# A change to a kernel

A Trainium2 kernel in raw Bass. Each change is traced through the code before it is run; then its result is given, and at the end why.

## The inputs

From the reference program:

~~~python
D_MODEL = 1024
BATCH = 1
SEQ = 256
DEPTH = 2
N_MIXERS = 2
N_A_LAYERS = (DEPTH + 1) // 2
N_B_LAYERS = DEPTH // 2
GLA_HEADS = 4
GLA_DK = (D_MODEL // 2) // GLA_HEADS
GLA_DV = D_MODEL // GLA_HEADS
GLA_GATE_RANK = 16
GLA_GATE_NORM = 16.0
GLA_CHUNK = 64
GLA_QK = GLA_HEADS * GLA_DK
GLA_V = GLA_HEADS * GLA_DV
GLA_IN = 2 * GLA_QK + 2 * GLA_V + 2 * GLA_GATE_RANK
DIFF_HEADS = 8
DIFF_DH = D_MODEL // DIFF_HEADS // 2
DIFF_QK = DIFF_HEADS * 2 * DIFF_DH
DIFF_V = DIFF_HEADS * 2 * DIFF_DH
DIFF_IN = 2 * DIFF_QK + DIFF_V
Q_BLOCK = 128
REL_BUCKETS = 32
REL_MAX_DIST = 128
D_FF = 2816
EPS = 1e-6
DEPTH_2 = 1
CTX_LEN = 256
GRID_W = 64
ATT_HEADS = 8
ATT_KV_HEADS = 2
ATT_GROUP = ATT_HEADS // ATT_KV_HEADS
ATT_HEAD_DIM = 64
WINDOW = 128
ATT_BLOCK = 128
ROPE_BASE = 10000.0
ROPE_AXIS_DIM = ATT_HEAD_DIM // 2
ML_HEADS = 4
ML_V_DIM = 128
ML_QK_DIM = 64
ML_CHUNK = 64
ML_CONV = 3
ATT_WIDTH = ATT_HEADS * ATT_HEAD_DIM
ATT_KV_WIDTH = ATT_KV_HEADS * ATT_HEAD_DIM
def setup_inputs(seed=0):
    out = dict(first_inputs(seed))
    for name, value in second_inputs(seed + 1).items():
        if name != "x":
            out[name + "_2"] = value
    return out
def setup_inputs(seed=0):
    import zlib
    import numpy as np
    out = dict(_drawn_inputs(seed))
    spreads = {}
    factors = {'gla_o_norm_g': 4.17,
     'diff_qk_norm_g': 4.176,
     'diff_subln_g': 6.499,
     'g_pre_mix_2': 5.955,
     'attn_sink_2': 8.0,
     'g_mlstm_out_2': 36.857,
     'g_post_mix_2': 18.347,
     'g_pre_ffn_2': 10.892,
     'g_post_ffn_2': 19.326}
    for name, (base, spread) in spreads.items():
        noise = np.random.default_rng([zlib.crc32(name.encode()), seed]).standard_normal(out[name].shape)
        drawn = base * np.exp(spread * noise) if base else spread * noise
        out[name] = __import__('jax').numpy.asarray(drawn.astype(out[name].dtype))
    for name, factor in factors.items():
        out[name] = (out[name] * factor).astype(out[name].dtype)
    return out
~~~

## The kernel

This version passes the check below. Parts that the changes do not touch are left out, as marked.

~~~python
from contextlib import ExitStack
import numpy as np
import concourse.bass as bass
from concourse import mybir
F32 = mybir.dt.float32
F32R = mybir.dt.float32r
U8 = mybir.dt.uint8
ALU = mybir.AluOpType
ACT = mybir.ActivationFunctionType
AX = mybir.AxisListType
P = 128
S = 256
D = 1024
KT = D // P
TT = S // P
FF = 2816
EPS = 1e-6
UC = 256
# ... lines 19 to 40 left out
def build_blocks(nc, A, C, out, stages=ALL_STAGES, scratch=None):
# ... lines 42 to 51 left out
    with ctx:
        def sb(name, shape, dt=F32):
            return ctx.enter_context(nc.sbuf_tensor(name, shape, dt))
        sems = {}
        def sem(name):
            if name not in sems:
                sems[name] = ctx.enter_context(nc.semaphore(name))
            return sems[name]
# ... lines 60 to 94 left out
        bank = [ctx.enter_context(nc.psum_tensor(f"bank{n}", [P, 512], F32)) for n in range(4)]
# ... lines 96 to 107 left out
        def split_hi(eng, u):
# ... lines 109 to 112 left out
            eng.activation(w_hi[:, slot, :], w_raw[:, slot, :], ACT.Copy).then_inc(sem("unit_hi"), 1)
        def split_lo(eng, u):
            slot = u % RING
            eng.wait_ge(sem("unit_hi"), u + 1)
            eng.tensor_tensor(w_lo[:, slot, :], w_raw[:, slot, :], w_hi[:, slot, :].bitcast(F32),
                              ALU.subtract).then_inc(sem("unit_split"), 1)
# ... lines 119 to 125 left out
        def split_next_lo(eng, name):
            if next_stage(name):
                split_lo(eng, base[next_stage(name)])
# ... lines 129 to 184 left out
        def norm_place(k):
            return bank[k // 2][:, (k % 2) * S:(k % 2 + 1) * S]
        def norm_vector(dve, n, h0, tok, g, mod=None, x=None, c0=0, unit=None):
            for t in range(TT):
                if t == 1 and unit is not None:
                    split_lo(dve, unit)
# ... lines 191 to 215 left out
        def norm_squares(eng, x, name=None, c0=0):
# ... lines 217 to 221 left out
        def norm_scalar(eng, n, h0, tok, g, mod=None):
            m = mods_before(n)
            for k in range(KT):
                if mod is None:
                    if k % 2 == 0:
                        eng.wait_ge(sem("norm_transposed"), 4 * n + k // 2 + 1)
                    eng.activation(h_hi[:, k, tok:tok + S], norm_place(k), ACT.Copy, scale=g(k))\
                        .then_inc(sem("h_hi_ready"), 1)
                else:
                    eng.wait_ge(sem("h_full_ready"), m * KT + k + 1)
                    eng.activation(h_hi[:, k, tok:tok + S], h_full[:, k, :], ACT.Copy)\
# ... lines 233 to 242 left out
        def keep_warm(pe, count):
            for _ in range(count):
                pe.matmul(bank[3][:, 0:P], ident[:, :], ident[:, :], start=True, stop=True)
# ... lines 246 to 256 left out
        GATE, UP, DOWN = bank[0], bank[1], acc
# ... lines 258 to 301 left out
        def ffn_scalar(eng, name):
            steps = index_ffn[name] * NI
            stage_norm_scalar(eng, name)
            for i in range(NI):
# ... lines 306 to 320 left out
                eng.activation(act_pair(name, i)[0], act_tiles, ACT.Copy).then_inc(sem("act_hi_ready"), 1)
# ... lines 322 to 330 left out
        def ffn_vector(eng, name):
            steps = index_ffn[name] * NI
            stage_norm_vector(eng, name)
            for i in range(NI):
                split_lo(eng, ffn_unit(name, i + 1, "gate") if i < NI - 1 else ffn_unit(name, i, "down"))
# ... lines 336 to 340 left out
                if i < NI - 1:
                    split_lo(eng, ffn_unit(name, i + 1, "up"))
# ... lines 343 to 345 left out
                if i < NI - 1:
                    split_lo(eng, ffn_unit(name, i, "down"))
                if ada_units(name, i):
                    ada_vector(eng, name, i)
                for j in range(ada_units(name, i + 1)):
                    split_lo(eng, ffn_unit(name, i + 1, "ada") + j)
# ... lines 352 to 439 left out
        def gla_scalar(eng, name):
            u = base[name]
            stage_norm_scalar(eng, name)
            def unit(n):
                if n + 3 < N_GLA_IN + 4:
                    split_hi(eng, u + n + 3)
                eng.wait_ge(sem("unit_used"), gla_unit_done(n))
                b = bank[n % 2]
                if n == 0:
                    eng.activation(gla_lr[0:32, :], b[96:128, 0:S], ACT.Copy).then_inc(sem("gla_copied"), 1)
                elif n < 5:
                    dst = (gla_q if n < 3 else gla_k)[:, 2 * ((n - 1) % 2):2 * ((n - 1) % 2) + 2, :]
                    eng.activation(dst.rearrange("p h t -> p (h t)"), b[:, :], ACT.Copy,
                                   scale=(GDK ** -0.5 if n < 3 else 1.0)).then_inc(sem("gla_copied"), 1)
                else:
                    dst = gla_g if n < 9 else gla_v
                    c = ((n - 5) % 4) * UC
                    eng.activation(dst[:, :, c:c + UC], b[:, :].rearrange("p (t c) -> p t c", t=TT),
                                   ACT.Silu if n < 9 else ACT.Copy).then_inc(sem("gla_copied"), 1)
            split_hi(eng, u + 2)
            unit(0)
            unit(1)
# ... lines 462 to 467 left out
            unit(2)
# ... lines 469 to 474 left out
            unit(3)
            unit(4)
# ... lines 477 to 484 left out
            for s in range(1, GLA_STEPS, 2):
                for n in range(s + 1, min(s + 3, GLA_STEPS)):
                    decay(n)
                unit(5 + s // 2)
# ... lines 489 to 495 left out
        def gla_vector(eng, name):
# ... lines 497 to 505 left out
            split_lo(eng, u + 2)
            split_lo(eng, u + 3)
# ... lines 508 to 514 left out
            split_lo(eng, u + 4)
            split_lo(eng, u + 5)
# ... lines 517 to 526 left out
            split_lo(eng, u + 6)
# ... lines 528 to 531 left out
            split_lo(eng, u + 7)
# ... lines 533 to 546 left out
            for t in range(TT):
                eng.tensor_copy(gla_s[:, t, t, :], bank[2 + t][:, :]).then_inc(sem("gla_kept"), 1)
            for s in range(GLA_STEPS):
# ... lines 550 to 563 left out
                if s % 2:
                    split_lo(eng, u + 8 + s // 2)
# ... lines 566 to 578 left out
            split_lo(eng, u + N_GLA_IN + 3)
# ... lines 580 to 626 left out
        def mixer_transpose(pe, name, src, ready):
            ready()
            for b in range(4):
                for k in range(2):
                    for t in range(TT):
                        kk = 2 * b + k
                        last = pe.transpose(bank[b][:, k * S + t * P:k * S + (t + 1) * P],
                                            src[:, t, kk * P:(kk + 1) * P], ident[:, :])
                last.then_inc(sem("mixer_transposed"), 1)
        def mixer_split_scalar(eng, name, scale_of=None):
            h0 = h_ready_before(name) + (16 if name == "mix" else 8)
            for b in range(4):
                eng.wait_ge(sem("mixer_transposed"), 4 * mixers_before(name) + b + 1)
                scale = scale_of(b) if scale_of else 1.0
                eng.activation(h_hi[:, 2 * b:2 * b + 2, S:2 * S], bank[b][:, :].rearrange("p (k t) -> p k t", k=2),
                               ACT.Copy, scale=scale).then_inc(sem("h_hi_ready"), 2)
        def mixer_split_vector(eng, name, scale_of=None):
            h0 = h_ready_before(name) + (16 if name == "mix" else 8)
            for b in range(4):
                eng.wait_ge(sem("h_hi_ready"), h0 + 2 * b + 2)
                scale = scale_of(b) if scale_of else 1.0
                eng.scalar_tensor_tensor(h_lo[:, 2 * b:2 * b + 2, S:2 * S],
                                         bank[b][:, :].rearrange("p (k t) -> p k t", k=2), scale,
# ... lines 650 to 657 left out
        def gla_tensor(pe, name):
# ... lines 659 to 661 left out
            def unit(n):
                if n >= 2:
                    pe.wait_ge(sem("gla_copied"), n - 1)
                b = bank[n % 2]
                if n == 0:
                    last = transposed_columns(pe, u, [b[:, 0:S]], S, S, h_wait=h0)
                elif n < 5:
                    last = transposed_columns(pe, u + n, [b[:, 0:S], b[:, S:2 * S]], S, S)
                else:
                    last = natural_columns(pe, u + n, [b[:, 0:UC], b[:, UC:2 * UC]], S)
                last.then_inc(sem("unit_used"), 1)
            unit(0)
            unit(1)
            pe.wait_ge(sem("gla_copied"), 1)
            pe.wait_ge(sem("small_loaded"), small_value())
            for z in range(8):
                d, h = z // 4, z % 4
                last = pe.matmul(acc_bank[z // 2][:, (z % 2) * S:(z % 2 + 1) * S],
                                 gla_w2[0:32, d, h * GDK:(h + 1) * GDK], gla_lr[0:32, :], start=True, stop=True)
                if z % 2:
                    last.then_inc(sem("gla_logits"), 1)
            for n in range(2, 5):
                unit(n)
            pe.wait_ge(sem("gla_copied"), 5)
            for t in range(TT):
                for h in range(GH):
                    c = slice(t * P, (t + 1) * P)
                    last = pe.matmul(bank[2 + t][:, h * P:(h + 1) * P], gla_k[:, h, c], gla_q[:, h, c],
                                     start=True, stop=True)
            last.then_inc(sem("gla_own"), 1)
            pe.wait_ge(sem("gla_min"), 8)
            for s in range(GLA_STEPS):
                m, backwards, _, _ = gla_level(s)
                pe.wait_ge(sem("gla_weighted"), s + 1)
                if s >= 2:
                    pe.wait_ge(sem("gla_kept"), 2 * s)
                w = gla_u[:, s % 2, :].rearrange("p (h t i) -> p h t i", h=GH, t=TT)
                if m < P:
                    pairs = [(0, 0), (1, 1)]
                else:
                    pairs = [(1, 0)] if backwards else [(0, 1)]
                for n, (j, i) in enumerate(pairs):
                    for h in range(GH):
                        last = pe.matmul(acc_bank[2 * (s % 2) + n][:, h * P:(h + 1) * P], w[:, h, j, :], w[:, h, i, :],
                                         start=True, stop=True)
                last.then_inc(sem("gla_scores"), 1)
                if s % 2:
                    unit(5 + s // 2)
            pe.wait_ge(sem("gla_copied"), N_GLA_IN)
            pe.wait_ge(sem("gla_kept"), 2 * GLA_STEPS + 2)
            for i in range(TT):
                for h in range(GH):
                    for j in range(TT):
                        last = pe.matmul(acc[:, i, h * GDV:(h + 1) * GDV], gla_s[:, j, i, h * P:(h + 1) * P],
                                         gla_v[:, j, h * GDV:(h + 1) * GDV], start=j == 0, stop=j == 1)
                last.then_inc(sem("gla_out"), 1)
            mixer_transpose(pe, name, gla_o, lambda: pe.wait_ge(sem("gla_normed"), 2 * GH))
            mixer_project(pe, name, u + N_GLA_IN)
        N_DIFF_IN = 12
        STRIP_COPIES = 16
        diff_e = region(0, 2, 2, 2 * S)
        diff_qkv = region(2048, N_DIFF_IN, TT, UC)
        diff_p = region(2048, 2, 2 * S)
        diff_pt = region(3072, 2, 2 * S)
        diff_o = region(4096, TT, D)
        diff_sq = region(8192, 8 * TT * UC)
        diff_q = region(8192, DH, S)
        diff_k = region(10240, DH, S)
        diff_osq = region(8192, TT * D)
        diff_bias = region(12288, DH, TT, S)
        diff_lv = region(16384, 4, DDH)
        diff_dot = region(16640, 2)
        diff_neg_lam = region(16642, 1)
        diff_qg = region(16643, 1)
        diff_og = region(16644, 1)
        diff_max = region(16648, DH, 4)
        diff_sum = region(16680, DH, 4)
        diff_inv = region(16712, DH, 4)
        diff_junk = region(16768, 2, DDH)
        bucket_in = region(12930, 2 * S)
        table_in = region(13442, DH)
        strip_out = region(17920, 2 * S)
        def diff_sync(sp, name):
            u = base[name]
            w = A["diff_w_in"][0].rearrange("(k p) c -> p k c", p=P)
            for j in range(N_DIFF_IN):
                load_unit(sp, u + j, w[:, :, j * UC:(j + 1) * UC])
            wo = A["diff_w_out"][0].rearrange("(n k p) c -> p n k c", p=P, k=2)
            for n in range(4):
                load_unit(sp, u + N_DIFF_IN + n, wo[:, n])
        def diff_scalar(eng, name):
            u = base[name]
            stage_norm_scalar(eng, name)
            split_hi(eng, u + 2)
# ... lines 756 to 771 stand in the diff
                eng.wait_ge(sem("diff_transposed"), hp + 1)
                eng.wait_ge(sem("diff_gains"), 2)
                eng.activation(diff_q[:, 2 * hp:2 * hp + 2, :].rearrange("p h t -> p (h t)"), acc_bank[hp], ACT.Copy,
                               scale=diff_qg[:, :]).then_inc(sem("diff_q_ready"), 1)
            def exps(h):
                eng.wait_ge(sem("diff_max_ready"), h + 1)
                for n in range(4):
                    c, t = n // 2, n % 2
                    e = diff_e[:, h % 2, c, t * S:(t + 1) * S]
                    eng.activation(e, e, ACT.Exp, bias=diff_max[:, h, n:n + 1], accum_out=diff_sum[:, h, n:n + 1])\
                        .then_inc(sem("diff_exps"), 1)
            exps(0)
            for h in range(DH):
                if h + 1 < DH:
                    exps(h + 1)
                eng.wait_ge(sem("diff_p_transposed"), h + 1)
# ... lines 788 to 793 stand in the diff
                    .then_inc(sem("diff_o_squared"), 1)
            mixer_split_scalar(eng, name, lambda b: diff_og[:, :])
            split_hi(eng, u + N_DIFF_IN + 3)
            split_next_hi(eng, name)
        def flat_qkv():
            return diff_qkv[:, :, :, :].rearrange("p a t c -> p (a t c)")
        def diff_vector(eng, name):
            u = base[name]
            stage_norm_vector(eng, name)
            split_lo(eng, u + 2)
            eng.wait_ge(sem("diff_loaded"), 16)
            for n in range(2):
                eng.scalar_tensor_tensor(diff_junk[:, n, :], diff_lv[:, 2 * n, :], 1.0, diff_lv[:, 2 * n + 1, :], ALU.mult,
                                         ALU.mult, accum_out=diff_dot[:, n:n + 1]).then_inc(sem("diff_dots"), 1)
            eng.tensor_scalar(diff_qg[:, :], cols[:, COL_QG:COL_QG + 1], DDH ** -0.5, None, ALU.mult)\
# ... lines 809 to 815 stand in the diff
                eng.wait_ge(sem("diff_squared"), t + 1)
                c = slice(t * 4 * TT * UC, (t + 1) * 4 * TT * UC)
# ... lines 818 to 829 stand in the diff
            for hp in range(4):
                eng.wait_ge(sem("diff_transposed"), 5 + hp)
                eng.tensor_scalar(diff_k[:, 2 * hp:2 * hp + 2, :].rearrange("p h t -> p (h t)"), bank[hp][:, :],
                                  cols[:, COL_KG:COL_KG + 1], None, ALU.mult).then_inc(sem("diff_k_ready"), 1)
            eng.wait_ge(sem("bias_loaded"), 16 * TT * P // STRIP_COPIES)
            def logits(h):
                eng.wait_ge(sem("diff_scores"), h + 1)
                for n in range(4):
                    c, t = n // 2, n % 2
                    eng.tensor_tensor_reduce(out=diff_e[:, h % 2, c, t * S:(t + 1) * S],
                                             in0=acc_bank[2 * (h % 2) + c][:, t * S:(t + 1) * S],
                                             in1=diff_bias[:, h, t, :], scale=1.0, scalar=-3.0e38, op0=ALU.add,
                                             op1=ALU.max, accum_out=diff_max[:, h, n:n + 1])\
                        .then_inc(sem("diff_maxed"), 1)
                eng.wait_ge(sem("diff_maxed"), 4 * h + 4)
                eng.tensor_scalar(diff_max[:, h, :], diff_max[:, h, :], -1.0, None, ALU.mult)\
                    .then_inc(sem("diff_max_ready"), 1)
            def combine(h):
                eng.wait_ge(sem("diff_exps"), 4 * h + 4)
                eng.reciprocal(diff_inv[:, h, :], diff_sum[:, h, :]).then_inc(sem("diff_inv_ready"), 1)
                eng.wait_ge(sem("diff_inv_ready"), h + 1)
                if h == 0:
                    eng.wait_ge(sem("diff_lam"), 1)
                eng.tensor_scalar(diff_inv[:, h, 2:4], diff_inv[:, h, 2:4], diff_neg_lam[:, :], None, ALU.mult)\
                    .then_inc(sem("diff_inv2_ready"), 1)
                eng.wait_ge(sem("diff_inv2_ready"), h + 1)
                for t in range(TT):
                    e2 = diff_e[:, h % 2, 1, t * S:(t + 1) * S]
                    eng.tensor_scalar(e2, e2, diff_inv[:, h, 2 + t:3 + t], None, ALU.mult)\
                        .then_inc(sem("diff_e2"), 1)
                if h >= 2:
                    eng.wait_ge(sem("diff_p_transposed"), h - 1)
                for t in range(TT):
                    eng.wait_ge(sem("diff_e2"), 2 * h + t + 1)
                    c = slice(t * S, (t + 1) * S)
                    eng.scalar_tensor_tensor(diff_p[:, h % 2, c], diff_e[:, h % 2, 0, c], diff_inv[:, h, t:t + 1],
                                             diff_e[:, h % 2, 1, c], ALU.mult, ALU.add)\
                        .then_inc(sem("diff_p_ready"), 1)
# ... lines 868 to 880 stand in the diff
            for t in range(TT):
                eng.wait_ge(sem("diff_o_squared"), t + 1)
                eng.tensor_reduce(ssq[:, t * DH:(t + 1) * DH],
                                  diff_osq[:, t * D:(t + 1) * D].rearrange("p (g d) -> p g d", d=P), AX.X, ALU.add)\
                    .then_inc(sem("diff_o_sums"), 1)
            eng.wait_ge(sem("mixer_rstd"), mixer_index(name, 2))
            for t in range(TT):
                g = diff_o[:, t, :].rearrange("p (g d) -> p g d", d=P)
                eng.tensor_tensor(g, g, rstd[:, t * DH:(t + 1) * DH].unsqueeze(2).broadcast_to([P, DH, P]), ALU.mult)\
                    .then_inc(sem("diff_normed"), 1)
            mixer_split_vector(eng, name, lambda b: diff_og[:, :])
            split_lo(eng, u + N_DIFF_IN + 3)
            split_next_lo(eng, name)
            residual_vector(eng, name, 1.0)
        def diff_pool(pool, name):
            stage_norm_pool(pool, name)
            k = index[name]
            for s in stages[:k]:
                if s == "gla":
                    pool.wait_ge(sem("x_updated"), 2 * index[s] + 2)
            if k == 0:
                store_strips(pool)
            pool.wait_ge(sem("strips_stored"), 16)
            pool.wait_ge(sem("cols_ready"), 1)
            for t in range(TT):
                for p in range(0, P, STRIP_COPIES):
                    src = bass.AP(scratch.tensor, S - 1 - t * P - p,
                                  [[2 * S - 1, STRIP_COPIES], [P * 2 * S, DH], [1, S]])
                    pool.dma_start(diff_bias[p:p + STRIP_COPIES, :, t, :], src).then_inc(sem("bias_loaded"), 16)
            pool.dma_start(diff_lv[:, :, :].rearrange("p a d -> p (a d)"),
                           A["diff_lambda"].rearrange("l a d -> l (a d)").broadcast_to([P, 4 * DDH]))\
                .then_inc(sem("diff_loaded"), 16)
            mixer_rstd(pool, name, 1, sem("diff_sums"), 2, 64, DDH)
            pool.wait_ge(sem("mixer_rstd"), mixer_index(name, 1))
            g = flat_qkv()[:, 4 * TT * UC:8 * TT * UC].rearrange("p (g d) -> p g d", d=DDH)
            pool.tensor_tensor(g, g, rstd[:, 32:64].unsqueeze(2).broadcast_to([P, 32, DDH]), ALU.mult)\
                .then_inc(sem("diff_scaled_k"), 1)
            mixer_rstd(pool, name, 2, sem("diff_o_sums"), 2, 2 * DH, P)
        def diff_tensor(pe, name):
            u = base[name]
# ... lines 921 to 930 stand in the diff
            pe.wait_ge(sem("h_ready"), h0 + KT)
            for n in range(8):
                if n == 0:
# ... lines 934 to 940 stand in the diff
                        c = hh * S + t * P
                        last = pe.transpose(b[:, c:c + P], diff_qkv[:, n, t, hh * P:(hh + 1) * P], ident[:, :])
                last.then_inc(sem("diff_transposed"), 1)
            def scores(h):
                if h == 0:
                    pe.wait_ge(sem("diff_q_ready"), 4)
                    pe.wait_ge(sem("diff_k_ready"), 4)
                if h >= 2:
                    pe.wait_ge(sem("diff_maxed"), 4 * (h - 2) + 4)
                for t in range(TT):
                    for c in range(2):
                        r = slice(c * DDH, (c + 1) * DDH)
                        last = pe.matmul(acc_bank[2 * (h % 2) + c][:, t * S:(t + 1) * S],
                                         diff_q[r, h, t * P:(t + 1) * P], diff_k[r, h, :], start=True, stop=True)
                last.then_inc(sem("diff_scores"), 1)
            scores(0)
            scores(1)
            for h in range(DH):
                pe.wait_ge(sem("diff_p_ready"), 2 * h + 2)
                if h >= 2:
                    pe.wait_ge(sem("diff_pt_ready"), h - 1)
                for k in range(TT):
                    for t in range(TT):
                        last = pe.transpose(bank[h % 2][:, k * S + t * P:k * S + (t + 1) * P],
                                            diff_p[:, h % 2, t * S + k * P:t * S + (k + 1) * P], ident[:, :])
# ... lines 966 to 977 stand in the diff
                last.then_inc(sem("diff_pv"), 1)
            mixer_transpose(pe, name, diff_o, lambda: pe.wait_ge(sem("diff_normed"), 2))
            mixer_project(pe, name, u + N_DIFF_IN)
        c_hi = h_hi[:, :, 0:P]
        c_lo = h_lo[:, :, 0:P]
        c_silu = ssq[:, 32:32 + 2 * KT]
        mod_rows = region(2048, 6 * D)
        ada_bias = region(8192 + P, 48)
        ada_bias_row = region(8192 + 2 * P, 2, D)
        post_gain_row = region(8192 + 2 * P + 2 * D, 2, D)
        halves = region(8192 + 2 * P + 4 * D, P + 2)
        ada_sum = region(8192 + 3 * P + 4 * D + 2, 4, KT, 2)
        ada_rows_in = region(8192 + 4 * P + 4 * D + 2, P)
        rows_in = region(8192, P)
        def ada_tensor(pe, u, i, j):
            if j == 0:
                if i == 1:
                    pe.wait_ge(sem("c_ready"), 1)
                else:
                    pe.wait_ge(sem("ada_copied"), i - 1)
            pe.wait_ge(sem("unit_split"), u + 1)
            hi, lo = as_columns(w_hi, u), as_columns(w_lo, u)
            o = bank[2][:, j * UC:(j + 1) * UC] if j < 2 else bank[3][:, 0:UC]
            for k in range(KT):
                pe.matmul(o, c_hi[:, k, :], hi[:, k, :], start=k == 0, stop=False)
                last = pe.matmul(o, c_lo[:, k, :], lo[:, k, :], start=False, stop=k == KT - 1)
            last.then_inc(sem("unit_used"), 1)
        def ada_vector(eng, name, i):
            eng.wait_ge(sem("unit_used"), ffn_unit(name, i, "ada") + ADA_PER_STEP)
            c = (i - 1) * ADA_PER_STEP * UC
            eng.tensor_copy(mod_rows[0:4, c:c + 2 * UC], bank[2][0:4, :])
            eng.tensor_copy(mod_rows[0:4, c + 2 * UC:c + 3 * UC], bank[3][0:4, 0:UC])\
                .then_inc(sem("ada_copied"), 1)
        ADA_SECTIONS = (0, 1, 3, 4)
        ADA_GATES = ((0, 2), (1, 5))
        def ada_finish_tensor(pe):
            pe.wait_ge(sem("ada_copied"), ADA_UNITS // ADA_PER_STEP)
            pe.wait_ge(sem("small_loaded"), small_value())
            for n, section in enumerate(ADA_SECTIONS):
                for k in range(KT):
                    c = section * D + k * P
                    at = (n * KT + k) * 2
                    last = pe.matmul(bank[2][:, at:at + 2], mod_rows[0:4, c:c + P], halves[0:4, 0:2],
                                     start=True, stop=True)
            last.then_inc(sem("ada_summed"), 1)
            for n in range(4):
                if n >= 1:
                    pe.wait_ge(sem("ada_taken"), n)
                c = ADA_GATES[n // 2][1] * D + (n % 2) * 512
                pe.matmul(bank[3 - n % 2][:, :], halves[0:4, 2:P + 2], mod_rows[0:4, c:c + 512], start=True,
                          stop=True).then_inc(sem("ada_summed"), 1)
        def ada_finish_vector(eng):
            eng.wait_ge(sem("ada_summed"), 1)
            eng.tensor_copy(ada_sum[:, :, :, :].rearrange("p a k c -> p (a k c)"), bank[2][:, 0:64])\
                .then_inc(sem("ada_taken"), 1)
            for n in range(4):
                eng.wait_ge(sem("ada_summed"), n + 2)
                c = slice((n % 2) * 512, (n % 2) * 512 + 512)
                eng.tensor_tensor(gate_row[:, n // 2, c], bank[3 - n % 2][:, :], ada_bias_row[:, n // 2, c], ALU.add)\
                    .then_inc(sem("ada_taken"), 1)
            eng.wait_ge(sem("ada_taken"), 1)
            for n, (who, shift, gain) in enumerate(((0, 0, COL_PREMIX), (1, 0, COL_PREMIX), (0, 2, COL_PREFFN))):
                section = ADA_SECTIONS[shift]
                eng.tensor_tensor(ada_col[:, n, 1, :], ada_sum[:, shift, :, who],
                                  ada_bias[:, section * KT:(section + 1) * KT], ALU.add)\
                    .then_inc(sem("ada_columns"), 1)
                eng.tensor_tensor(ada_col[:, n, 0, :], ada_sum[:, shift + 1, :, who],
                                  ada_bias[:, (section + 1) * KT:(section + 2) * KT], ALU.add)\
                    .then_inc(sem("ada_columns"), 1)
                eng.wait_ge(sem("ada_columns"), 3 * n + 2)
                eng.scalar_tensor_tensor(ada_col[:, n, 0, :], ada_col[:, n, 0, :], 1.0, cols[:, gain:gain + KT],
                                         ALU.add, ALU.mult).then_inc(sem("ada_columns"), 1)
        def ada_finish_pool(pool):
            pool.wait_ge(sem("ada_taken"), 5)
            pool.tensor_tensor(gate_row[:, :, :], gate_row[:, :, :], post_gain_row[:, :, :], ALU.mult)\
                .then_inc(sem("gates_ready"), 1)
        MIX_COL = [0, UC, 512, 2320 - P, 768, 1024, 1280, 1536, 1792, 2048]
        N_MIX_IN = len(MIX_COL)
        mix_out = region(0, TT, D)
        mix_ctx = region(4096, TT, D)
# ... lines 1058 to 1162 left out
        def mix_scalar(eng, name):
# ... lines 1164 to 1166 left out
            def unit(n):
                split_hi(eng, u + n + 3)
                eng.wait_ge(sem("unit_used"), u + n + 1)
                for j, number in enumerate(mix_banks(n)):
                    b = bank[MIX_BANK[number]]
                    two = b[:, :].rearrange("p (t c) -> p t c", t=2)
                    func = ACT.Copy
                    if n < 2:
                        dst = att_q[:, :, :].rearrange("p t (b g d) -> p t b g d", b=ATG, g=AKV)[:, :, :, n]
                        src = two.rearrange("p t (b d) -> p t b d", b=ATG)
                    elif n == 2:
                        dst, src = att_kv[:, 2 * j:2 * j + 2, :], two
                    elif n == 3:
                        dst, src = ml_gt[0:32, :], b[96:128, :]
                    elif n in (4, 5):
                        dst, src = ml_pad[:, 2 * (n - 4) + j, :, 1:S + 1], two
                    elif n in (6, 7):
                        dst, src = ml_v[:, 2 * j:2 * j + 2, (n - 6) * UC:(n - 5) * UC], two
                    else:
                        dst, src, func = ml_o[:, :, (n - 8) * UC:(n - 7) * UC], two, ACT.Sigmoid
                    eng.activation(dst, src, func).then_inc(sem("mix_copied"), 1)
            unit(0)
            unit(1)
            unit(2)
            unit(3)
            eng.wait_ge(sem("att_k_transposed"), 1)
            eng.activation(att_kt[:, :], acc_bank[0], ACT.Copy).then_inc(sem("att_k_ready"), 1)
# ... lines 1194 to 1203 left out
            for h in range(AH):
                if h + 1 < AH:
                    exps(h + 1)
                if h in (2, 4, 6):
                    unit(3 + h // 2)
# ... lines 1209 to 1211 left out
                eng.activation(att_pt[:, h % 2, 0, :], acc_bank[2], ACT.Copy).then_inc(sem("att_pt0_ready"), 1)
            eng.wait_ge(sem("ml_gates"), 1)
            b = [bank[MIX_BANK[number]] for number in mix_banks("gates")]
# ... lines 1215 to 1222 left out
            unit(7)
            unit(8)
            eng.wait_ge(sem("ml_fcol"), 1)
            eng.activation(st[:, 64:96], bank[MIX_BANK[mix_banks("fcol")[0]]][:, 0:32], ACT.Copy)\
# ... lines 1227 to 1230 left out
            unit(9)
# ... lines 1232 to 1240 left out
            for h in range(MH):
                eng.wait_ge(sem("ml_c_transposed"), h + 1)
                for t in range(TT):
                    eng.activation(ml_pt[:, t, :], bank[t][:, :], ACT.Copy).then_inc(sem("ml_pt_ready"), 1)
# ... lines 1245 to 1260 left out
        def mix_split_scalar(eng, name):
            for k in range(KT):
                if k % 2 == 0:
                    eng.wait_ge(sem("mixer_transposed"), 4 * mixers_before(name) + k // 2 + 1)
                eng.activation(h_hi[:, k, S:2 * S], bank[k // 2][:, (k % 2) * S:(k % 2 + 1) * S], ACT.Copy,
                               scale=mix_gain(k)).then_inc(sem("h_hi_ready"), 1)
        def mix_split_vector(eng, name):
            h0 = h_ready_before(name) + 16
            for k in range(KT):
                eng.wait_ge(sem("h_hi_ready"), h0 + 2 * (k // 2) + 2)
                eng.scalar_tensor_tensor(h_lo[:, k, S:2 * S], bank[k // 2][:, (k % 2) * S:(k % 2 + 1) * S],
# ... lines 1272 to 1295 left out
        def mix_vector(eng, name):
            u, n0, h0 = base[name], norms_before(name), h_ready_before(name)
            stage_norm_vector(eng, name)
            for n in range(2, 7):
                split_lo(eng, u + n)
# ... lines 1301 to 1317 left out
            def output(h):
# ... lines 1319 to 1323 left out
                for t in range(TT):
                    eng.tensor_scalar(mix_out[:, t, h * AHD:(h + 1) * AHD],
                                      bank[2 + h % 2][:, t * AHD:(t + 1) * AHD], att_inv[:, h * TT + t:h * TT + t + 1],
                                      None, ALU.mult).then_inc(sem("att_out"), 1)
            logits(0)
            for h in range(AH):
                if h + 1 < AH:
                    logits(h + 1)
                if h in (2, 4, 6):
                    split_lo(eng, u + 6 + h // 2)
# ... lines 1334 to 1354 left out
            split_lo(eng, u + 10)
# ... lines 1356 to 1370 left out
            split_lo(eng, u + 11)
            split_lo(eng, u + 12)
# ... lines 1373 to 1429 left out
            split_lo(eng, u + N_MIX_IN + 3)
            split_next_lo(eng, name)
            post_vector(eng, name, 0, 2)
        def ml_output(eng, h):
            eng.wait_ge(sem("ml_pv"), h + 1)
            eng.tensor_copy(mix_out[:, :, 512 + h * MDV:512 + (h + 1) * MDV],
                            bank[2 + h % 2][:, 0:TT * MDV].rearrange("p (t c) -> p t c", t=TT))\
                .then_inc(sem("ml_o_copied"), 1)
        def mix_tensor(pe, name):
# ... lines 1439 to 1444 left out
            def unit(n):
                numbers = mix_banks(n)
                for number in numbers:
                    free(number)
                b = [bank[MIX_BANK[number]] for number in numbers]
                views = [v[:, a * UC:(a + 1) * UC] for v in b for a in range(2)]
                if n < 2:
                    last = natural_columns(pe, u + n, views, S, h_wait=h0 + KT if n == 0 else None)
                elif n == 2:
                    last = natural_columns(pe, u + n, views, 0)
                elif n in (3, 4, 5):
                    last = transposed_columns(pe, u + n, [v[:, :] for v in b], 0, 2 * S)
                elif n in (6, 7):
                    last = natural_columns(pe, u + n, views, 0)
                else:
                    last = natural_columns(pe, u + n, views, S)
                last.then_inc(sem("unit_used"), 1)
            unit(0)
            unit(1)
            unit(2)
            unit(3)
# ... lines 1466 to 1489 left out
            for h in range(AH):
# ... lines 1491 to 1506 left out
                for t in range(TT):
                    for k in range(4):
                        last = pe.matmul(bank[2 + h % 2][:, t * AHD:(t + 1) * AHD], att_pt[:, h % 2, t, k * P:(k + 1) * P],
                                         att_kv[:, k, P + g * AHD:P + (g + 1) * AHD], start=k == 0, stop=k == 3)
                last.then_inc(sem("att_pv"), 1)
                if h % 2 and h < 6:
                    unit(4 + h // 2)
# ... lines 1514 to 1516 left out
            for kind in range(2):
                free(numbers[kind])
                last = pe.matmul(bank[MIX_BANK[numbers[kind]]][0:8, :], ml_gate_pick[0:32, kind, :], ml_gt[0:32, :],
                                 start=True, stop=True)
            last.then_inc(sem("ml_gates"), 1)
            unit(7)
            unit(8)
# ... lines 1524 to 1526 left out
            for d, rows in enumerate((ml_ff, ml_fb)):
                for t in range(TT):
                    at = (2 * d + t) * 8
                    last = pe.matmul(bank[MIX_BANK[number]][:, at:at + 8], rows[0:8, S + t * P:S + (t + 1) * P],
                                     ident[0:8, 0:8], start=True, stop=True)
            last.then_inc(sem("ml_fcol"), 1)
            unit(9)
# ... lines 1534 to 1553 left out
            for h in range(MH):
# ... lines 1555 to 1559 left out
                for t in range(TT):
                    for k in range(4):
                        last = pe.transpose(bank[t][:, k * P:(k + 1) * P], ml_w[h % 2][:, 0, t, k * P:(k + 1) * P],
# ... lines 1563 to 1569 left out
                for t in range(TT):
                    for k in range(4):
                        last = pe.matmul(bank[2 + h % 2][:, t * MDV:(t + 1) * MDV], ml_pt[:, t, k * P:(k + 1) * P],
# ... lines 1573 to 1629 left out
        def condition_scalar(eng):
            if with_ada:
# ... lines 1632 to 1635 left out
                eng.activation(c_hi[:, :, 0:2], both, ACT.Copy).then_inc(sem("c_hi_ready"), 1)
                eng.activation(c_lo[:, :, 0:2], both, ACT.Copy).then_inc(sem("c_hi_ready"), 1)
# ... lines 1638 to 1699 left out
        def stage_norm_vector(eng, name):
            norm_vector(eng, *stage_norm(name), x=x_sb, unit=base[name] + 1)
# ... lines 1702 to 1744 left out
        def _(eng):
            start_vector(eng)
            split_lo(eng, 0)
# ... lines 1748 to 1782 left out
    both = np.concatenate([np.zeros((S, S)), window], 1).astype(np.float32)
# ... lines 1784 to 1826 left out
~~~

## The check

Each version is built for the chip and then run in the instruction-level simulator with its race detector on. The run must end, and the outputs must be finite and agree with the reference within bounds. A version can fail by a data race, a semaphore race, a deadlock, NaN or inf, wrong values, a read of memory that it has not written, or a refusal by the build. The simulator fills memory that was never written with NaN and refuses most reads of bytes that still belong to an earlier tile. The race detector takes semaphore waits and drains, with what follows from them, as order. Queue order serves between TensorE's matmuls and transposes, except in the row-tile case below; on another engine it does not order a compute instruction's write after an earlier compute instruction's read, whatever the distance. It also counts as data races, when nothing orders them, two engines on one PSUM bank and 32-partition quadrant, reads included; two matmuls from different row tiles of one tiling mode into one bank and quadrant; and two Pool instructions in which different Q7 cores both read or both write the same 16 partitions, the cores being counted from each operand's start partition. A wait on an engine's compute instruction covers its earlier compute instructions. Most reads of SBUF or PSUM bytes last written under another tensor's name are refused, padding included.

## Change 1, to the kernel above

~~~diff
--- before.py
+++ after.py
@@ -756,16 +756,15 @@
             def unit(j):
                 split_hi(eng, u + j + 3)
                 eng.wait_ge(sem("unit_used"), u + j + 1)
-                eng.activation(diff_qkv[:, j, :, :].rearrange("p t c -> p (t c)"), bank[j % 3][:, :], ACT.Copy)\
+                b = bank[j % 3] if j < 8 else bank[3]
+                eng.activation(diff_qkv[:, j, :, :].rearrange("p t c -> p (t c)"), b[:, :], ACT.Copy)\
                     .then_inc(sem("diff_copied"), 1)
-            for j in range(9):
+            for j in range(8):
                 unit(j)
             for t in range(2):
                 eng.wait_ge(sem("diff_copied"), 4 * t + 4)
                 c = slice(t * 4 * TT * UC, (t + 1) * 4 * TT * UC)
                 eng.activation(diff_sq[:, c], flat_qkv()[:, c], ACT.Square).then_inc(sem("diff_squared"), 1)
-            for j in range(9, N_DIFF_IN):
-                unit(j)
             eng.wait_ge(sem("diff_dots"), 2)
             eng.activation(diff_dot[:, :], diff_dot[:, :], ACT.Exp).then_inc(sem("diff_exp_dots"), 1)
             for hp in range(4):
@@ -788,6 +787,8 @@
                 if h >= 2:
                     eng.wait_ge(sem("diff_pv"), h - 1)
                 eng.activation(diff_pt[:, h % 2, :], bank[h % 2][:, :], ACT.Copy).then_inc(sem("diff_pt_ready"), 1)
+                if h % 2 == 0:
+                    unit(8 + h // 2)
             eng.wait_ge(sem("diff_o_copied"), DH)
             for t in range(TT):
                 eng.activation(diff_osq[:, t * D:(t + 1) * D], diff_o[:, t, :], ACT.Square)\
@@ -809,7 +810,7 @@
                 .then_inc(sem("diff_gains"), 1)
             eng.tensor_scalar(diff_og[:, :], cols[:, COL_SUBLN:COL_SUBLN + 1], 1.0 - LAM_INIT, None, ALU.mult)\
                 .then_inc(sem("diff_gains"), 1)
-            for j in range(9):
+            for j in range(8):
                 split_lo(eng, u + j + 3)
             n_group = 4 * TT * UC // DDH
             for t in range(2):
@@ -818,12 +819,10 @@
                 eng.tensor_reduce(ssq[:, t * n_group:(t + 1) * n_group],
                                   diff_sq[:, c].rearrange("p (g d) -> p g d", d=DDH), AX.X, ALU.add)\
                     .then_inc(sem("diff_sums"), 1)
-                split_lo(eng, u + 12 + t)
             eng.wait_ge(sem("mixer_rstd"), mixer_index(name, 1))
             g = flat_qkv()[:, 0:4 * TT * UC].rearrange("p (g d) -> p g d", d=DDH)
             eng.tensor_tensor(g, g, rstd[:, 0:n_group].unsqueeze(2).broadcast_to([P, n_group, DDH]), ALU.mult)\
                 .then_inc(sem("diff_scaled_q"), 1)
-            split_lo(eng, u + 14)
             eng.wait_ge(sem("diff_exp_dots"), 1)
             eng.scalar_tensor_tensor(diff_neg_lam[:, :], diff_dot[:, 1:2], LAM_INIT, diff_dot[:, 0:1], ALU.subtract,
                                      ALU.subtract).then_inc(sem("diff_lam"), 1)
@@ -868,13 +867,15 @@
             def output(h):
                 eng.wait_ge(sem("diff_pv"), h + 1)
                 eng.tensor_copy(diff_o[:, :, h * P:(h + 1) * P],
-                                bank[2 + h % 2][:, 0:TT * P].rearrange("p (t c) -> p t c", t=TT))\
+                                bank[2][:, (h % 2) * S:(h % 2 + 1) * S].rearrange("p (t c) -> p t c", t=TT))\
                     .then_inc(sem("diff_o_copied"), 1)
             logits(0)
             for h in range(DH):
                 if h + 1 < DH:
                     logits(h + 1)
                 combine(h)
+                if h % 2 == 0:
+                    split_lo(eng, u + 11 + h // 2)
                 if h >= 1:
                     output(h - 1)
             output(DH - 1)
@@ -921,10 +922,10 @@
             stage_norm_tensor(pe, name)
             h0 = h_ready_before(name)
             def unit(j, h_wait=None):
-                b = bank[j % 3]
+                b = bank[j % 3] if j < 8 else bank[3]
                 natural_columns(pe, u + j, [b[:, 0:UC], b[:, UC:2 * UC]], S, h_wait)\
                     .then_inc(sem("unit_used"), 1)
-            for j in range(N_DIFF_IN):
+            for j in range(8):
                 if j >= 3:
                     pe.wait_ge(sem("diff_copied"), j - 2)
                 unit(j, None if j else h0)
@@ -934,7 +935,7 @@
                     pe.wait_ge(sem("diff_scaled_q"), 1)
                 if n == 4:
                     pe.wait_ge(sem("diff_scaled_k"), 1)
-                    pe.wait_ge(sem("diff_copied"), N_DIFF_IN)
+                    pe.wait_ge(sem("diff_copied"), 8)
                 b = acc_bank[n] if n < 4 else bank[n - 4]
                 for hh in range(2):
                     for t in range(TT):
@@ -966,12 +967,19 @@
                 last.then_inc(sem("diff_p_transposed"), 1)
                 if h + 2 < DH:
                     scores(h + 2)
+                if h % 2 == 0:
+                    if h >= 2:
+                        pe.wait_ge(sem("diff_copied"), 8 + h // 2)
+                    else:
+                        pe.wait_ge(sem("diff_k_ready"), 4)
+                    unit(8 + h // 2)
+                    pe.wait_ge(sem("diff_copied"), 9 + h // 2)
                 pe.wait_ge(sem("diff_pt_ready"), h + 1)
-                if h >= 2:
-                    pe.wait_ge(sem("diff_o_copied"), h - 1)
+                if h >= 1:
+                    pe.wait_ge(sem("diff_o_copied"), h)
                 for t in range(TT):
                     for k in range(TT):
-                        last = pe.matmul(bank[2 + h % 2][:, t * P:(t + 1) * P],
+                        last = pe.matmul(bank[2][:, (h % 2) * S + t * P:(h % 2) * S + (t + 1) * P],
                                          diff_pt[:, h % 2, k * S + t * P:k * S + (t + 1) * P],
                                          diff_qkv[:, 8 + h // 2, k, (h % 2) * P:(h % 2 + 1) * P],
                                          start=k == 0, stop=k == 1)
~~~

### Trace

1. Hunks in order.
 - Scalar `unit`: units 8 to 11 now read `bank[3]`; the first loop stops at 8; the trailing `range(9, N_DIFF_IN)` loop goes.
 - Scalar head loop: `unit(8 + h // 2)` after the `diff_pt` copy on even h.
 - Vector: the split loop shrinks to u+3..u+10; `split_lo` of u+12, u+13 and u+14 leaves the sums phase.
 - Vector head loop: `output` reads halves of `bank[2]`; `split_lo(u + 11 + h // 2)` on even h, before `output(h - 1)`.
 - Tensor: unit loop to 8; `bank[3]` for later units; the k-transpose wait falls from 12 to 8.
 - Tensor head loop: units 8 to 11 on even h with waits on `diff_copied` and `diff_k_ready`; PV goes to halves of `bank[2]`; its wait becomes `diff_o_copied >= h` from h=1.

2. Unit coverage. Scalar splits u+2, then u+3..u+10 for j=0..7, then u+11..u+14 for j=8..11, then u+15. Vector `split_lo` goes u+2, u+3..u+10, u+11..u+14 at h=0,2,4,6, then u+15. Both orders are consecutive, so the counts in `unit_hi` and `unit_split` still name the right unit. Tensor runs 0..7, then 8..11. Each counter has one incrementing engine in the printed lines.

3. Is V stored over something live? `diff_qkv` is `region(2048, 12, 2, 256)`, elements 2048 to 8192, 512 a unit. `diff_p` is 2048..3072 (units 0, 1), `diff_pt` 3072..4096 (units 2, 3), `diff_o` 4096..6144 (units 4 to 7). V units 8..11 occupy 6144..8192, and `diff_sq`/`diff_q` start at 8192. No head-loop buffer shares V's bytes, so the late copies land on free space.

4. Do the Square and sums need units past 7? Squares read `flat_qkv()[:, 0:4096]`, units 0..7, behind `diff_copied >= 4` and `>= 8`; unit 7 makes the count 8. The q and k scaling use the same range. Nothing there misses a V unit.

5. The lowered wait, `diff_copied >= 8`. Transposes n=4..7 write banks 0..3. Banks 0 to 2 were last read by scalar copies of units 6, 7 and 5; count 8 covers them all. Bank 3 has no projection before this point. The k data itself is behind `diff_scaled_k`.

6. Bank 3, first trip. Vector reads it for hp=3 into `diff_k`. Tensor at h=0 waits `pe.wait_ge(sem("diff_k_ready"), 4)` before unit 8, which the vector meets only after that read. Scalar reads the bank after `unit_used >= u+9`. Tensor then waits `diff_copied >= 9`. At h=2 unit 9 waits 9 again, so the scalar read precedes the rewrite; at h=6 unit 11 waits 11 and then 12. `mixer_transpose` into bank 3 therefore also follows the last scalar read. Vector does not touch bank 3 in the loop. Ordered throughout.

7. Bank 2, shared by both parities. The PSUM page of the Trainium skill makes two engines on one bank and quadrant collide even at disjoint columns, so separate halves would not suffice alone. PV(0) follows `diff_k_ready >= 4`, so vector's read of bank 2 for hp=2 is over. PV(1) waits `diff_o_copied >= 1`, i.e. `output(0)` complete. PV(4) waits 4 and PV(7) waits 7. `output(h)` waits `diff_pv >= h+1`, incremented by the last matmul of PV(h), and PV(h+1) waits that output. Writes and reads strictly alternate.

8. Accumulation flags in bank 2. A `start=True` clears the bits of the whole bank on its quadrants, not data. For each t, k=0 and k=1 run adjacent, so no group is open when the next start comes. The other half's values have already been copied. In bank 3 the two output columns go through the same `natural_columns` call as before, only with another bank. Its body is not printed, but the bank layout it receives is identical.

9. Deadlock, h=0. Vector: logits(0), logits(1), combine(0), then `split_lo(u+11)`, which needs scalar's `split_hi(u+11)`. Scalar: exps(0), exps(1), waits `diff_p_transposed >= 1`, copies `diff_pt`, then unit 8. Tensor: waits `diff_p_ready >= 2` (combine(0)), transposes, scores(2) without a maxed cycle (logits(0) gives 4), unit 8 needing the split of u+8, already made before the loop. It then waits count 9, which scalar supplies. Even if `split_hi(u+11)` wants unit 8 used (a three-slot ring; RING is not printed), tensor has issued unit 8 without needing that split. No cycle.

10. Deadlock, h=2. Scalar reaches exps(3), needing logits(3), which needs scores(3) from tensor h=1; vector runs logits(3) before combine(2). Tensor h=1 needed `diff_o_copied >= 1`: `output(0)` after combine(1), whose exps(1) is long done. Tensor h=2 takes combine(2), transposes, scores(4) behind maxed 12 (logits(2)), unit 9 with split u+9, then count 10. Scalar: pt(2) needs `diff_pv >= 1`, then unit 9. Vector: `split_lo(u+12)` follows scalar's split, then `output(1)` on `diff_pv >= 2`. Tensor then sees `diff_o_copied >= 2`. It advances.

11. Deadlock, h=6 and h=7. Scalar exps(7) needs logits(7), run by vector before combine(6). Unit 11 needs split u+11, made at vector's h=0. `split_hi(u+14)` precedes the wait on `unit_used >= u+12`; with a three-slot ring it needs unit 11, which tensor issues before waiting for count 12. `split_lo(u+14)` then precedes `output(5)`, which lets PV(6) go. At h=7 PV waits `diff_o_copied >= 7`, i.e. `output(6)`, after combine(7). The closing `output(DH - 1)` follows PV(7), and `mixer_project`'s first units have their splits. The trip closes.

12. Is V written before read, and read from the right unit? PV(h) reads `diff_qkv[:, 8 + h // 2]`; at even h tensor waits `diff_copied >= 9 + h // 2`, the count that unit 8 + h//2 produces. Odd h reuses that unit.

13. Are the projection inputs still alive? Units 8..11 read the normed `h_hi`/`h_lo` at columns S to 2S. `mixer_split_scalar` rewrites them only after `mixer_transposed`, queued on tensor after unit 11; the vector split waits on scalar. The full wait on `h_ready` sits before the k transposes, so later units need none.

14. Same-engine reuse of `diff_e`. logits(2) rewrites slot 0 read by combine(0). It waits `diff_scores >= 3`, and scores(2) follows tensor's `diff_p_ready >= 2`. The change leaves scores ahead of the new unit, so that chain stands. `diff_p` and `diff_pt` waits are intact too.

15. Row tiles. Scores for c=0 and c=1 use different row halves and different acc banks; the added full-height matmuls go to `bank[3]`, away from both. Operands are legal: ScalarE reads PSUM into SBUF, VectorE copies 256 fp32 columns.

16. Weighing. Ring waits inside `split_hi`, the loads and `natural_columns` are unprinted, though unit order into them is unchanged. The riskiest new access is PV(h) into the single `bank[2]` while vector may be reading it; `pe.wait_ge(sem("diff_o_copied"), h)` closes it. The forecast is a pass.

Verdict before the run: it passes the check (chance of passing: 90 in 100).

### Result

The version passed the check. It also gave the right result on a Trainium2 chip.

## Why change 1 passed

A near version failed with a data race:

~~~text
PsumBankConflict: PSUM bank conflict (core 0): PE WRITE(bank2) and the earlier DVE READ(bank2) both use PSUM bank 6, partitions 0-31, and nothing orders them: the earlier instruction is DVE instruction #462 and engine PE is only synchronized with DVE instructions through #461.
Prior Instruction I-3057 : DVE TensorCopy wait:S[diff_pv]>=1 out=[dt.float32@arena_set+4096:[[18736, 128], [1024, 2], [1, 128]]] in=[dt.float32@bank2_set:[[512, 128], [1, 256]]]  update:S[diff_o_copied]++1
[cut]
~~~

From that version to this one:

~~~diff
--- before.py
+++ after.py
@@ -976,6 +976,6 @@
                     pe.wait_ge(sem("diff_copied"), 9 + h // 2)
                 pe.wait_ge(sem("diff_pt_ready"), h + 1)
-                if h >= 2:
-                    pe.wait_ge(sem("diff_o_copied"), h - 1)
+                if h >= 1:
+                    pe.wait_ge(sem("diff_o_copied"), h)
                 for t in range(TT):
                     for k in range(TT):
~~~

The change puts every head's PV result into one bank: `bank[2][:, (h % 2) * S:(h % 2 + 1) * S]`, where the old code alternated `bank[2 + h % 2]`. The old wait `diff_o_copied >= h - 1` from h=2 allowed one uncopied head, which was safe while neighbouring heads used two banks.

With one bank, PV(h) must follow output(h-1), although that reads the other half. The rule comes from the check and the PSUM page: two engines on one bank and quadrant collide, disjoint columns included. `if h >= 1:` with `pe.wait_ge(sem("diff_o_copied"), h)` supplies the order: PV(1) waits 1, PV(7) waits 7. `output(h)` waits `diff_pv >= h + 1`, so the two alternate.

The near version kept the old wait. Its message names DVE instruction #462, a TensorCopy waiting `S[diff_pv]>=1`, reading 256 columns of bank2 into arena offset 4096: output(0). The PE write is not identified by id; it is likely PV(1), which had no `diff_o_copied` wait there. PE was ordered only through #461, likely the last `diff_p_ready` increment of combine(1), which stands just before output(0). The new wait for 1 covers #462.

The trace in hindsight. The forecast was right. Step 7 decided it: it states that separate halves do not suffice and closes PV(1) with `diff_o_copied >= 1`, the very order the near version lacked.

Recounted: V units at 6144 to 8192, the `diff_copied` waits 9 at h=2 and 11 then 12 at h=6, maxed 12 for scores(4), and split units u+11 to u+14.

Steps 9 and 11 assumed a three-slot ring, with `RING` not printed; steps 8 and 13 relied on the unprinted body of `natural_columns`. The pass settles those doubts for this version in the simulator, and the chip run gave the right result.

To carry over. When results that alternated between two PSUM banks are packed into halves of one bank, check that each matmul waits for the previous result's evacuation, not the one before it, because disjoint columns of a bank and quadrant still collide.
